# A change to a kernel

A Trainium2 kernel in raw Bass. Each change is traced through the code before it is run; then its result is given, and at the end why.

## The inputs

From the reference program:

~~~python
D_MODEL = 1024
BATCH = 1
SEQ = 256
DEPTH = 1
DEC_BATCH = 8
DEC_SEQ = 4
PAST_LEN = 2048
PAGE_SIZE = 128
D_MIX = D_MODEL
GLA_WIDTH = D_MIX // 2
GLA_HEADS = 4
GLA_DV = GLA_WIDTH // GLA_HEADS
GLA_KDIM = GLA_WIDTH // 2
GLA_DK = GLA_KDIM // GLA_HEADS
GLA_LOWRANK = 16
GLA_NORMALIZER = 16.0
HGRN_WIDTH = D_MIX - GLA_WIDTH
HGRN_EXPAND = 128
HGRN_HEADS = HGRN_WIDTH // HGRN_EXPAND
HGRN_DK = HGRN_EXPAND
HGRN_FDIM = HGRN_HEADS * HGRN_DK
HGRN_DV = HGRN_WIDTH // HGRN_HEADS
D_IN = 2 * GLA_KDIM + 2 * GLA_WIDTH + GLA_LOWRANK + 2 * HGRN_FDIM + 2 * HGRN_WIDTH
CHUNK = 64
N_EXPERTS = 32
TOP_K = 4
D_FF = D_MODEL
SWIGLU_LIMIT = 7.0
SWIGLU_ALPHA = 1.702
MOE_BLOCK = 128
PLE_DIM = 256
EPS = 1e-6
kernel_name = 'hymba_gla_hgrn2_moe_ple_step'
_drawn_inputs = setup_inputs
def setup_inputs(seed: int = 0) -> dict:
    key = jax.random.key(seed)
    ks = jax.random.split(key, 25)
    f32 = jnp.float32
    def nrm(k, shape, scale):
        return jax.random.normal(k, shape, f32) * scale
    return {
        'x_prompt': nrm(ks[0], (BATCH, SEQ, D_MODEL), 1.0),
        'x_sample': nrm(ks[1], (DEC_BATCH, DEC_SEQ, D_MODEL), 1.0),
        'p_prompt': nrm(ks[2], (DEPTH, BATCH, SEQ, PLE_DIM), 1.0),
        'p_sample': nrm(ks[3], (DEPTH, DEC_BATCH, DEC_SEQ, PLE_DIM), 1.0),
        'state_gla': nrm(ks[4], (DEPTH, DEC_BATCH, GLA_HEADS, GLA_DK, GLA_DV), 0.5),
        'state_hgrn': nrm(ks[5], (DEPTH, DEC_BATCH, HGRN_HEADS, HGRN_DK, HGRN_DV), 0.5),
        'g_mix': 1.0 + nrm(ks[6], (DEPTH, D_MODEL), 0.1),
        'w_in': nrm(ks[7], (DEPTH, D_MODEL, D_IN), D_MODEL ** -0.5),
        'w_gk2': nrm(ks[8], (DEPTH, GLA_LOWRANK, GLA_KDIM), GLA_LOWRANK ** -0.5),
        'b_gk2': nrm(ks[9], (DEPTH, GLA_KDIM), 0.1),
        'gn_gla': 1.0 + nrm(ks[10], (DEPTH, GLA_DV), 0.1),
        'lb_logits': nrm(ks[11], (DEPTH + 1, HGRN_FDIM), 0.1),
        'gn_hgrn': 1.0 + nrm(ks[12], (DEPTH, HGRN_DV), 0.1),
        'w_out': nrm(ks[13], (DEPTH, D_MIX, D_MODEL), D_MIX ** -0.5),
        'g_ffn': 1.0 + nrm(ks[14], (DEPTH, D_MODEL), 0.1),
        'w_router': nrm(ks[15], (DEPTH, D_MODEL, N_EXPERTS), D_MODEL ** -0.5),
        'b_router': nrm(ks[16], (DEPTH, N_EXPERTS), 0.01),
        'w_gu': nrm(ks[17], (DEPTH, N_EXPERTS, D_MODEL, 2 * D_FF), D_MODEL ** -0.5),
        'b_gu': nrm(ks[18], (DEPTH, N_EXPERTS, 2 * D_FF), 0.02),
        'w_dn': nrm(ks[19], (DEPTH, N_EXPERTS, D_FF, D_MODEL), D_FF ** -0.5),
        'b_dn': nrm(ks[20], (DEPTH, N_EXPERTS, D_MODEL), 0.02),
        'g_ple': 1.0 + nrm(ks[21], (DEPTH, D_MODEL), 0.1),
        'w_ple_gate': nrm(ks[22], (DEPTH, D_MODEL, D_MODEL), D_MODEL ** -0.5),
        'w_ple_proj': nrm(ks[23], (DEPTH, PLE_DIM, D_MODEL), PLE_DIM ** -0.5),
        'g_final': 1.0 + nrm(ks[24], (D_MODEL,), 0.1),
    }
def setup_inputs(seed=0):
    import zlib
    import numpy as np
    out = dict(_drawn_inputs(seed))
    spreads = {}
    factors = {'b_gu': 6.013, 'b_dn': 6.925, 'g_ple': 3.56}
    for name, (base, spread) in spreads.items():
        noise = np.random.default_rng([zlib.crc32(name.encode()), seed]).standard_normal(out[name].shape)
        drawn = base * np.exp(spread * noise) if base else spread * noise
        out[name] = __import__('jax').numpy.asarray(drawn.astype(out[name].dtype))
    for name, factor in factors.items():
        out[name] = (out[name] * factor).astype(out[name].dtype)
    return out
~~~

## The kernel

This version passes the check below. Parts that the changes do not touch are left out, as marked.

~~~python
from contextlib import ExitStack
import concourse.bass as bass
from concourse import mybir
F32 = mybir.dt.float32
I32 = mybir.dt.int32
U32 = mybir.dt.uint32
ALU = mybir.AluOpType
ACT = mybir.ActivationFunctionType
AX_X = mybir.AxisListType.X
P = 128
BANK = 512
EPS = 1e-6
SLOTS = 64
SWIGLU_LIMIT = 7.0
SWIGLU_ALPHA = 1.702
GLA_NORMALIZER = 16.0
CHUNK = 64
class Links:
    def __init__(self, eng, sem, base=0):
        self.eng, self.sem, self.base, self.n = eng, sem, base, 0
    def add(self, ins):
        self.n += 1
        ins.then_inc(self.sem, 1)
    def wait(self):
        self.eng.wait_ge(self.sem, self.base + self.n)
def build(nc, io, out):
    D = io["x_prompt"].shape[2]
    L = io["x_prompt"].shape[1]
    SB, SL = io["x_sample"].shape[:2]
    S = SB * SL
    T = L + S
    E = io["w_router"].shape[2]
    FF = io["w_dn"].shape[2]
    PLE = io["w_ple_proj"].shape[1]
    GH, GK, GV = io["state_gla"].shape[2:]
    HH, HK, HV = io["state_hgrn"].shape[2:]
    RANK = io["w_gk2"].shape[1]
    KD = D // P
    KF = FF // P
    TT = L // P
    NT = TT + 1
    NCH = L // CHUNK
    PAIRS = GH * GK // P
    HEADS = GH + HH
    KU = PAIRS + HH
    TOPK = 4
    BLOCKS = -(-T // SLOTS)
# ... lines 48 to 50 left out
    G = 4
# ... lines 52 to 60 left out
    NG = len(group_cols)
    Z_Q1, Z_K1, Z_Q2, Z_F2, Z_V, Z_I2, Z_G1, Z_G2 = 0, 2, 4, 8, 12, 16, 20, 24
    NZ = NG * G
    WSLOTS = 4
    UNITS = KD + KF // 2
    UCOLS = 2 * FF
    assert 2 * FF == 2 * D
    with ExitStack() as ctx:
        def sb(name, shape, dt=F32):
            return ctx.enter_context(nc.sbuf_tensor(name, shape, dt))
        def sem(name):
            return ctx.enter_context(nc.semaphore(name))
        ring = sb("ring", [P, UNITS * UCOLS])
        at = [0]
        def carve(*dims):
            n = 1
            for d in dims:
                n *= d
            v = ring[:, at[0]:at[0] + n]
            at[0] += n
            if len(dims) == 1:
                return v
            names = "abcd"[:len(dims)]
            return v.rearrange("p (" + " ".join(names) + ") -> p " + " ".join(names),
                               **{k: d for k, d in zip(names, dims)})
# ... lines 86 to 114 left out
        gbuf, ubuf, sbuf, hidT, xrow, yrow = (blk[:, i * bc:(i + 1) * bc] for i in range(6))
# ... lines 116 to 119 left out
        aT = sb("aT", [P, KD, T])
        acc = sb("acc", [P, KD, T])
        s0 = sb("s0", [P, 2, SB, P])
        QUAD = 4
        assert E % QUAD == 0 and KD * QUAD * SLOTS <= min(KD * T, 2 * SB * P)
        xsT = [v[:, 0:KD * QUAD * SLOTS].rearrange("p (c x s) -> p c x s", c=KD, x=QUAD)
               for v in (aT[:].rearrange("p c t -> p (c t)"), s0[:].rearrange("p i b v -> p (i b v)"))]
# ... lines 127 to 132 left out
        smp = sb("smp", [P, 2, P])
        smask = sb("smask", [P, SB])
        squares = tok[:].rearrange("p t d -> p (t d)")[:, 0:KD * T].rearrange("p (c t) -> p c t", t=T)
        pgt = blk[:, 0:2 * T].rearrange("p (i t) -> p i t", t=T)
        fin = blk[:, 2 * T:(2 + KD) * T].rearrange("p (c t) -> p c t", t=T)
        vmask = sb("vmask", [P, 2, SB, P])
        after_v = vmask[:, 1].rearrange("e b v -> e (b v)")
        lgs = after_v[0:E, 0:T]
        gateT = after_v[:, T:2 * T]
        rcol = sb("rcol", [P, NT])
        rinv = sb("rinv", [P, T])
        lnbuf = sb("lnbuf", [P, T])
        ident = sb("ident", [P, P])
        ones = sb("ones", [P, P])
        upper = sb("upper", [P, P])
        reset = sb("reset", [P, T])
        maskf = ring[:, BLOCKS * SLOTS:BLOCKS * SLOTS + P + 32]
        maski = sb("maski", [P, P + 32], I32)
        b_dn = vmask[:, 0].rearrange("e b v -> e (b v)")
        seqmask = sb("seqmask", [32, SB])
        iota_i = ring[:, 0:BLOCKS * SLOTS].bitcast(I32)
        iota1 = sb("iota1", [P, BLOCKS * SLOTS])
        eps = sb("eps", [P, 1])
        NV = 4 * KD + PAIRS + 2 * HH + 2
        vec_rows = sb("vec_rows", [NV, P])
        vecT = sb("vecT", [P, NV])
        V_MIX, V_FFN, V_PLE, V_FIN, V_BGK = 0, KD, 2 * KD, 3 * KD, 4 * KD
        V_LB = V_BGK + PAIRS
        V_GN = V_LB + 2 * HH
        lbt = sb("lbt", [P, 6, HH])
        r1w = sb("r1w", [P, KD, RANK])
        r1T = sb("r1T", [RANK, T])
        gk2 = sb("gk2", [RANK, GH * GK])
        dec = sb("dec", [P, KU, NCH + SB])
        w_rt = sb("w_rt", [P, KD, E])
        b_rt = sb("b_rt", [P, E])
        bgu = sb("bgu", [P, 2 * FF])
        ehot = sb("ehot", [P, SLOTS])
        pT = sb("pT", [P, PLE // P, T])
        w_pp = sb("w_pp", [P, PLE // P, D])
        logit = sb("logit", [P, NT, E])
        top8 = sb("top8", [P, NT, 8])
        idx8 = sb("idx8", [P, NT, 8], U32)
        idxf = sb("idxf", [P, NT, TOPK])
# ... lines 177 to 189 left out
        ps = ctx.enter_context(nc.psum_tensor("ps", [P, 8, BANK], F32))
# ... lines 191 to 204 left out
        bgu_loaded = sem("bgu_loaded")
        bdn_loaded = sem("bdn_loaded")
        gateT_done = sem("gateT_done")
        gateT_copied = sem("gateT_copied")
# ... lines 209 to 258 left out
        h_done = sem("h_done")
# ... lines 260 to 263 left out
        pp_done = sem("pp_done")
        pp_copied = sem("pp_copied")
# ... lines 266 to 273 left out
        pk_ready = sem("pk_ready")
        gate_done = sem("gate_done")
        pk_exp = sem("pk_exp")
        memb_ready = sem("memb_ready")
        rank_done = sem("rank_done")
        cnt_ready = sem("cnt_ready")
        u_loaded = [sem(f"u_loaded{i}") for i in range(UNITS)]
        u_used = sem("u_used")
        sel_ready = sem("sel_ready")
        selg_ready = sem("selg_ready")
        ehot_ready = sem("ehot_ready")
        tok_zeroed = sem("tok_zeroed")
        rows_zeroed = sem("rows_zeroed")
# ... lines 287 to 323 left out
        LOOP_G = 5
        LATE = LOOP_G * G
        LATE_HEADS = (0, 2, 3, 5)
        SQ_LAST = 1 + KD + KD // 2
        SUM_BANK = (7, 0, 5, 5)
        CB_BANK = (6, 7, 4, 5)
        LAST_BANK = (0, 6, 2, 4)
        XG_BANK = (2, 3, 6, 7)
        PAIRS_E = E // 2
        CB_ALL = (PAIRS_E - 1) * (KD // 2)
        U_ALL = E * UNITS
        def unit_src(e, c):
            if c < KD:
                return io["w_gu"][0, e, c * P:(c + 1) * P, :]
            c = 2 * (c - KD)
            return io["w_dn"][0, e, c * P:(c + 2) * P, :].rearrange("(c p) n -> p c n", p=P)
        def unit_dst(c):
            v = ring[:, c * UCOLS:(c + 1) * UCOLS]
            return v if c < KD else v.rearrange("p (c n) -> p c n", c=2)
        def most_rows(eng):
            eng.wait_ge(cnt_ready, 1)
            return eng.value_load(cnt_i[0:1, E:E + 1], min_val=0, max_val=T)
        def overflow_blocks(eng, most, body, after=None):
            n = eng.alloc_register(f"blocks_{eng.engine.name}")
            eng.reg_mov(n, 0)
            with eng.If(most > SLOTS):
                with eng.Fori(0, E) as e:
                    c = eng.value_load(cnt_i[0:1, bass.ds(e, 1)], min_val=0, max_val=T)
                    with eng.Fori(1, BLOCKS) as j:
                        with eng.If(c > j * SLOTS):
                            body(eng.snap(n, min_val=0, max_val=E * BLOCKS), e, j)
                            eng.reg_add(n, n, 1)
                if after:
                    after(eng.snap(n, min_val=1, max_val=E * BLOCKS))
        @block.sync
        def _(sp):
            cols = [(io["w_in"], c0 + j * P) for c0 in group_cols for j in range(G)]
            cols += [(io["w_out"], j * P) for j in range(KD)]
            def load_cols(i):
                w, c0 = cols[i]
                if i >= WSLOTS:
                    last = i - WSLOTS
                    if last < NZ:
                        sp.wait_ge(z_done, last + 1)
                    else:
                        sp.wait_ge(h_done, last - NZ + 1)
                sp.dma_start(wst[:, i % WSLOTS], w[0, :, c0:c0 + P].rearrange("(c p) n -> p c n", p=P)) \
                    .then_inc(w_loaded[i % WSLOTS], 16)
            def state_dram(gla, hgrn, u):
                if u < PAIRS:
                    return gla[0][:, 2 * u:2 * u + 2].rearrange("b h k v -> (h k) b v")
                return hgrn[0][:, u - PAIRS].rearrange("b k v -> k b v")
            def load_state(u):
                sp.dma_start(states[u], state_dram(io["state_gla"], io["state_hgrn"], u)).then_inc(state_loaded[u], 16)
            for i in range(LATE + G):
                load_cols(i)
                if i == NZ // 2:
                    for u in range(2):
                        load_state(u)
            sp.wait_ge(att_done, HEADS)
            for u in range(2, KU):
                load_state(u)
            for i in range(LATE + G, NZ):
# ... lines 387 to 393 left out
                    load_cols(NZ + LATE_HEADS.index(h))
                if h >= GH or h % 2 == 1:
                    u = h // 2 if h < GH else h - GH + PAIRS
                    sp.wait_ge(su_used, h + 1)
                    sp.dma_start(state_dram(out[4], out[5], u), states[u]).then_inc(s0_stored, 16)
            sp.wait_ge(su_done, HEADS)
            sp.dma_start(b_dn[0:E, :], io["b_dn"][0]).then_inc(bdn_loaded, 16)
            sp.wait_ge(o_ready, HEADS)
            sp.wait_ge(sp_stored, 16 * 2)
            sp.wait_ge(s0_stored, 16 * KU)
            for c in range(UNITS):
                if c < KD - WSLOTS:
                    load_cols(NZ + WSLOTS + c)
                sp.dma_start(unit_dst(c), unit_src(0, c)).then_inc(u_loaded[c], 16)
            for e in range(1, E):
                for c in range(UNITS):
                    sp.wait_ge(u_used, (e - 1) * UNITS + c + 1)
                    sp.dma_start(unit_dst(c), unit_src(e, c)).then_inc(u_loaded[c], 16)
            most = most_rows(sp)
            def load_block(n, e, j):
                sp.wait_ge(u_used, U_ALL)
                sp.wait_ge(ov_sel, n * 2 + 1)
                for c in range(UNITS):
                    sp.dma_start(unit_dst(c), unit_src(e, c)).then_inc(u_loaded[c], 16)
            def reload_last(n):
                sp.wait_ge(ov_added, n * KD)
                sp.dma_start(unit_dst(UNITS - 1), unit_src(E - 1, UNITS - 1)).then_inc(u_loaded[UNITS - 1], 16)
            overflow_blocks(sp, most, load_block, reload_last)
            for c in range(KD // 2):
                sp.wait_ge(u_used, U_ALL - UNITS + c + 1)
                sp.dma_start(ring[:, c * UCOLS:(c + 1) * UCOLS].rearrange("p (c n) -> p c n", c=2),
                             io["w_ple_gate"][0, 2 * c * P:(2 * c + 2) * P, :].rearrange("(c p) n -> p c n", p=P)) \
                    .then_inc(pg_loaded, 16)
            for t in range(TT):
                sp.wait_ge(out_copied[t], 1)
                sp.dma_start(out[0][0, t * P:(t + 1) * P, :], tok[:, t, :]).then_inc(out_stored, 16)
            sp.wait_ge(out_copied[TT], 2)
# ... lines 431 to 433 left out
        def _(pool):
# ... lines 435 to 444 left out
            pool.affine_select(out=ident[:], in_=ident[:], compare_op=ALU.not_equal, fill=1.0, base=0,
                               pattern=[[-1, P]], channel_multiplier=1).then_inc(consts_ready, 1)
            pool.dma_start(bgu[0:E, :], io["b_gu"][0]).then_inc(bgu_loaded, 16)
            pool.affine_select(out=upper[:], in_=ones[:], compare_op=ALU.is_gt, fill=0.0, base=0,
                               pattern=[[1, P]], channel_multiplier=-1).then_inc(consts_ready, 1)
# ... lines 450 to 474 left out
            pool.memset(rankp[:], 0.0).then_inc(rows_zeroed, 1)
            pool.memset(vmask[:], 0.0).then_inc(rows_zeroed, 1)
            pool.wait_ge(rows_zeroed, 2)
            pool.wait_ge(qk_ready, 1)
# ... lines 479 to 492 left out
        def _(act):
# ... lines 494 to 513 left out
            def inv_rms(k):
                act.wait_ge(ss_ready, k + 1)
                to, src = (slice(0, E), slice(E, 2 * E)) if k == 1 else (slice(0, P), slice(0, P))
                lk.add(act.activation(lnbuf[to], ps[src, SUM_BANK[k], 0:T], ACT.Ln, bias=eps[src, 0:1], scale=1.0 / D))
                lk.wait()
                act.activation(rinv[to], lnbuf[to], ACT.Exp, scale=-0.5).then_inc(rinv_ready, 1)
# ... lines 520 to 532 left out
            def copy_groups(g0, g1):
                with act.Fori(g0, g1) as g:
                    for j in range(G):
                        act.wait_ge(z_done, g * G + (j + 1))
                        act.copy(z[:, bass.ds(g * G + j, 1), :], ps[:, j:j + 1, 0:T]).then_inc(z_copied, 1)
# ... lines 538 to 553 left out
            act.wait_ge(z_copied, LATE)
            act.activation(acc[:, 0:G, :], z[:, Z_I2:Z_I2 + G, :], ACT.Sigmoid).then_inc(sig_ready, 1)
            def copy_late(i, bank):
                act.wait_ge(z_done, LATE + i + 1)
                act.copy(z[:, LATE + i, :], ps[:, bank, 0:T]).then_inc(z_copied, 1)
            for i in range(G):
                copy_late(i, (6, 7, 0, 1)[i])
            act.wait_ge(z_copied, LATE + G)
            act.wait_ge(v_ready, 1)
            act.activation(acc[:, 0:G, :], z[:, Z_G1:Z_G1 + G, :], ACT.Sigmoid).then_inc(sig_ready, 1)
            def heads_rinv(i):
                act.wait_ge(oss_ready, 4 * (i + 1))
                a = osq[:, 4 * i:4 * (i + 1), :]
                lk.add(act.activation(a, ps[:, 0:4, 0:T], ACT.Ln, bias=eps[:, 0:1], scale=1.0 / P))
                lk.wait()
                act.activation(a, a, ACT.Exp, scale=-0.5).then_inc(orinv_ready, 1)
            for h in range(HEADS):
                act.wait_ge(o_done, h + 1)
                act.copy(o_raw[:, h, :], ps[:, 4, 0:T]).then_inc(o_copied, 1)
                act.activation(osq[:, h, :], ps[:, 4, 0:T], ACT.Square).then_inc(osq_ready, 1)
                if h in LATE_HEADS:
# ... lines 575 to 585 left out
            act.wait_ge(rc_done, 1)
            act.copy(rcol[:, 0:TT], ps[:, 1, 0:TT * P:P]).then_inc(rc_copied, 1)
            act.copy(rcol[0:S, TT:NT], ps[0:S, 1, TT * P:TT * P + 1]).then_inc(rc_copied, 1)
            act.wait_ge(rc_copied, 2)
            for t, (t0, n) in enumerate(tiles):
                act.wait_ge(xn_done, t + 1)
                act.activation(tok[0:n, t, :], ps[0:n, 2 + 2 * t:4 + 2 * t, :].rearrange("p b n -> p (b n)"), ACT.Copy,
                               scale=rcol[0:n, t:t + 1]).then_inc(xn_copied, 1)
            act.wait_ge(pk_ready, 1)
            act.activation(pk[:], pk[:], ACT.Exp).then_inc(pk_exp, 1)
            act.wait_ge(gateT_done, 1)
            act.copy(gateT[0:E, :], ps[0:E, 0, 0:T]).then_inc(gateT_copied, 1)
            def copy_gathered(g, j):
                act.wait_ge(xg_done, QUAD * g + j + 1)
                bank = XG_BANK[j] if g == 0 else 2
                act.copy(xsT[g % 2][:, 2 * j:2 * j + 2].rearrange("p c x s -> p (c x s)"), ps[:, bank, :]).then_inc(xs_copied, 1)
            def copy_rows(e):
                act.wait_ge(u_used, (e + 1) * UNITS)
                to = y2[e // 2 % 2][(e % 2) * SLOTS:(e % 2 + 1) * SLOTS]
                for half in range(2):
                    act.copy(to[:, half * BANK:(half + 1) * BANK], ps[half * SLOTS:(half + 1) * SLOTS, 5, :]).then_inc(yr_copied, 1)
            for j in range(QUAD):
                copy_gathered(0, j)
            for e in range(E):
# ... lines 610 to 613 left out
                act.wait_ge(hT_done, e + 1)
                act.copy(hidT, ps[:, 3, :]).then_inc(hT_copied, 1)
                if e + QUAD < E:
                    copy_gathered(e // QUAD + 1, e % QUAD)
                if e % 2 == 1:
                    act.wait_ge(st_done, e // 2 + 1)
                    act.copy(selT[:], ps[:, 3, 0:T]).then_inc(st_copied, 1)
                if e < KD:
                    act.wait_ge(pp_done, e + 1)
                    act.copy(acc[:, e, :], ps[:, 4, 0:T]).then_inc(pp_copied, 1)
            copy_rows(E - 1)
            most = most_rows(act)
            def extra_block(n, e, j):
                act.wait_ge(ov_xs_done, n + 1)
                act.copy(xrow, ps[:, 2, :]).then_inc(ov_xs_copied, 1)
                act.wait_ge(ov_xT_done, n + 1)
                act.copy(xsel, ps[:, 3, :]).then_inc(ov_xT_copied, 1)
                act.wait_ge(ov_gate, n + 1)
                act.activation(sbuf, gbuf, ACT.Sigmoid, scale=SWIGLU_ALPHA).then_inc(ov_sig, 1)
                act.wait_ge(ov_hT_done, n + 1)
                act.copy(hidT, ps[:, 4, :]).then_inc(ov_hT_copied, 1)
                act.wait_ge(ov_st_done, n + 1)
                act.copy(selT1, ps[:, 4, 0:T]).then_inc(ov_st_copied, 1)
                act.wait_ge(ov_y_done, n + 1)
                act.copy(yrow, ps[:, 5, :]).then_inc(ov_y_copied, 1)
                act.wait_ge(ov_added, n * KD + KD)
            overflow_blocks(act, most, extra_block)
# ... lines 641 to 653 left out
            act.wait_ge(rc_done, 2)
            act.copy(rcol[:, 0:TT], ps[:, 1, 0:TT * P:P]).then_inc(rc_copied, 1)
            act.copy(rcol[0:S, TT:NT], ps[0:S, 1, TT * P:TT * P + 1]).then_inc(rc_copied, 1)
            act.wait_ge(rc_copied, 4)
            act.activation(tok[:, 0, :], ps[:, 6:8, :].rearrange("p b n -> p (b n)"), ACT.Copy, scale=rcol[:, 0:1]) \
                .then_inc(out_copied[0], 1)
            act.activation(tok[0:S, TT, 0:BANK], ps[0:S, 4, :], ACT.Copy, scale=rcol[0:S, TT:NT]).then_inc(out_copied[TT], 1)
        @block.tensor
        def _(pe):
            def mm(o, lhsT, rhs, start, stop):
                return pe.matmul(o, lhsT, rhs, start=start, stop=stop, skip_group_check=True)
            pe.wait_ge(consts_ready, 2)
# ... lines 666 to 673 left out
            def project_chunk(j, a):
                for c in range(KD):
                    if a is acc and j == 0:
                        pe.wait_ge(xg0_ready, c + 1)
                    ins = mm(ps[:, j, 0:T], wst[:, j, c, :], a[:, c, :], c == 0, c == KD - 1)
                ins.then_inc(z_done, 1)
# ... lines 680 to 712 left out
            def project_late(i, bank):
                pe.wait_ge(w_loaded[i % G], 16 * (LOOP_G + i // G + 1))
                for c in range(KD):
                    ins = mm(ps[:, bank, 0:T], wst[:, i % G, c, :], aT[:, c, :], c == 0, c == KD - 1)
                ins.then_inc(z_done, 1)
# ... lines 718 to 760 left out
            def unit(h):
                return h // 2 if h < GH else h - GH + PAIRS
            def q_decayed(h):
                return qb_pad[:, unit(h), h % 2, :] if h < GH else e_b[:, unit(h), :]
# ... lines 765 to 774 left out
            def head_sums(h):
                pe.wait_ge(osq_ready, h + 1)
                if h == 0:
                    pe.wait_ge(smp_ready, 2)
                if h == 4:
                    pe.wait_ge(orinv_ready, 1)
                mm(ps[:, h % 4, 0:T], ones[:], osq[:, h, :], True, True).then_inc(oss_ready, 1)
# ... lines 782 to 810 left out
            def stream_chunk(c):
                pe.wait_ge(sq_ready, 1 + c + 1)
                pe.wait_ge(xg_ready, c + 1)
                ins = mm(ps[E:2 * E, SUM_BANK[1], 0:T], ones[:, 0:E], squares[:, c, :], c == 0, c == KD - 1)
                if c == KD - 1:
                    ins.then_inc(ss_ready, 1)
                ins = mm(ps[0:E, 1, 0:T], w_rt[:, c, :], aT[:, c, :], c == 0, c == KD - 1)
                if c == KD - 1:
                    ins.then_inc(lg_done, 1)
            def project_out(c, h0, h1):
                for h in range(h0, h1):
                    ins = mm(ps[:, 4 + c % 4, 0:T], wst[:, (NZ + c) % WSLOTS, h, :], acc[:, h, :], h == 0, h == HEADS - 1)
                return ins
# ... lines 824 to 851 left out
            def rinv_columns(bank):
                for t, (t0, n) in enumerate(tiles):
                    ins = pe.transpose(ps[0:n, bank, t * P:t * P + E], rinv[0:E, t0:t0 + n], ident[0:E, 0:E])
                ins.then_inc(rc_done, 1)
# ... lines 856 to 869 left out
            ins.then_inc(gateT_done, 1)
            pe.wait_ge(gateT_copied, 1)
            pe.wait_ge(xn_copied, NT)
            pe.wait_ge(bdn_loaded, 16)
            pe.wait_ge(bgu_loaded, 16)
            pe.wait_ge(tok_zeroed, 2)
            pe.wait_ge(rows_zeroed, 2)
            def halves(bank, lhsT, rhs0, rhs1, start, stop):
                mm(ps[0:SLOTS, bank, :], lhsT, rhs0, start, stop)
                return mm(ps[SLOTS:P, bank, :], lhsT, rhs1, start, stop)
            def gather_chunk(g, c):
                j = c // 2
                if c % 2 == 0:
                    if g:
                        pe.wait_ge(xs_copied, QUAD * g + j)
                    if j == 0:
                        pe.wait_ge(sel_ready, g + 1)
# ... lines 887 to 893 left out
            def combine(p, c, bank):
                ins = mm(ps[:, bank, 0:T], y2[p % 2][:, c * P:(c + 1) * P], selT[:], True, p > 0)
                if p == 0:
                    ins = mm(ps[:, bank, 0:T], b_dn[:, c * P:(c + 1) * P], gateT, False, True)
                return ins
            def combine_half(p, half):
                pe.wait_ge(yr_copied, 4 * p + 4)
                pe.wait_ge(st_copied, p + 1)
                if 4 * p + 2 * half:
                    pe.wait_ge(rows_added, 4 * p + 2 * half)
                if half:
                    pe.wait_ge(yr_copied, 4 * p + 6)
                for i in (2, 3, 0, 1):
                    ins = combine(p, 4 * half + i, CB_BANK[i])
                    if i % 2:
                        ins.then_inc(cb_done, 1)
            def bias(e):
                pe.wait_ge(ehot_ready, e + 1)
                for b in range(2):
                    halves(b, ehot[:], bgu[:, b * FF:b * FF + BANK], bgu[:, b * FF + BANK:(b + 1) * FF], True, False)
            def gate_up(e, c):
                pe.wait_ge(u_loaded[c], 16 * e + 16)
                if e % QUAD == 0 and c % 2 == 0:
                    pe.wait_ge(xs_copied, e + c // 2 + 1)
                for b in range(2):
                    w0 = c * UCOLS + b * FF
                    ins = halves(b, xsT[e // QUAD % 2][:, c, e % QUAD, :], ring[:, w0:w0 + BANK], ring[:, w0 + BANK:w0 + FF],
                                 False, c == KD - 1)
                ins.then_inc(u_used, 1)
            for c in range(4):
                gather_chunk(0, c)
            for e in range(E):
                g, j = e // QUAD, e % QUAD
# ... lines 927 to 944 left out
                pe.wait_ge(hT_copied, e + 1)
                if e:
                    pe.wait_ge(yr_copied, 2 * e)
                if e >= 2:
                    pe.wait_ge(rows_added, 2 * (e - 2) + 1)
                for c in range(KF // 2):
                    pe.wait_ge(u_loaded[KD + c], 16 * e + 16)
                    for k in range(2):
                        kc = 2 * c + k
                        x0 = (kc % (KF // 2)) * P + (kc // (KF // 2)) * SLOTS
                        w0 = (KD + c) * UCOLS + k * D
                        ins = halves(5, hidT[:, x0:x0 + SLOTS], ring[:, w0:w0 + BANK], ring[:, w0 + BANK:w0 + D],
                                     kc == 0, kc == KF - 1)
                    ins.then_inc(u_used, 1)
                    if c == 1 and e % 2 == 1:
                        pe.wait_ge(selg_ready, g + 1)
                        for t, (t0, m) in enumerate(tiles):
                            ins = pe.transpose(ps[:, 3, t0:t0 + m], selg[0:m, t, j - 1:j + 1, :].rearrange("p a s -> p (a s)"),
                                               ident[0:m, 0:m])
                        ins.then_inc(st_done, 1)
                    if c == 2 and e < KD:
                        if e:
                            pe.wait_ge(pp_copied, e)
                        for k in range(PLE // P):
                            ins = mm(ps[:, 4, 0:T], w_pp[:, k, e * P:(e + 1) * P], pT[:, k, :], k == 0, k == PLE // P - 1)
                        ins.then_inc(pp_done, 1)
                if e < KD:
                    pe.wait_ge(pp_copied, e + 1)
            most = most_rows(pe)
            def extra_block(n, e, j):
                pe.wait_ge(yr_copied, 2 * E)
                pe.wait_ge(st_copied, PAIRS_E)
                pe.wait_ge(rows_added, CB_ALL)
                pe.wait_ge(ov_sel, n * 2 + 1)
                for t, (t0, m) in enumerate(tiles):
                    ins = halves(2, sel[0:m, t, 0, :], tok[0:m, t, 0:D // 2], tok[0:m, t, D // 2:D], t == 0, t == NT - 1)
                ins.then_inc(ov_xs_done, 1)
                for b in range(2):
                    halves(b, ehot[:], bgu[:, b * FF:b * FF + BANK], bgu[:, b * FF + BANK:(b + 1) * FF], True, False)
                pe.wait_ge(ov_xs_copied, n + 1)
                for c in range(KD // 2):
                    ins = pe.transpose(ps[:, 3, c * P:(c + 1) * P], xrow[:, c * P:(c + 1) * P], ident[:])
                ins.then_inc(ov_xT_done, 1)
                pe.wait_ge(ov_xT_copied, n + 1)
                for c in range(KD):
                    x0 = (c % (KD // 2)) * P + (c // (KD // 2)) * SLOTS
                    pe.wait_ge(u_loaded[c], n * 16 + (16 * E + 16))
                    for b in range(2):
                        w0 = c * UCOLS + b * FF
                        ins = halves(b, xsel[:, x0:x0 + SLOTS], ring[:, w0:w0 + BANK], ring[:, w0 + BANK:w0 + FF], False, c == KD - 1)
                ins.then_inc(ov_gu_done, 1)
                pe.wait_ge(ov_hid, n + 1)
                for c in range(KF // 2):
                    ins = pe.transpose(ps[:, 4, c * P:(c + 1) * P], ubuf[:, c * P:(c + 1) * P], ident[:])
                ins.then_inc(ov_hT_done, 1)
                pe.wait_ge(ov_hT_copied, n + 1)
                pe.wait_ge(ov_sel, n * 2 + 2)
                for t, (t0, m) in enumerate(tiles):
                    ins = pe.transpose(ps[:, 4, t0:t0 + m], selg[0:m, t, 0:2, :].rearrange("p a s -> p (a s)"), ident[0:m, 0:m])
                ins.then_inc(ov_st_done, 1)
                for c in range(KF // 2):
                    pe.wait_ge(u_loaded[KD + c], n * 16 + (16 * E + 16))
                    for k in range(2):
                        kc = 2 * c + k
                        x0 = (kc % (KF // 2)) * P + (kc // (KF // 2)) * SLOTS
                        w0 = (KD + c) * UCOLS + k * D
                        ins = halves(5, hidT[:, x0:x0 + SLOTS], ring[:, w0:w0 + BANK], ring[:, w0 + BANK:w0 + D],
                                     kc == 0, kc == KF - 1)
                ins.then_inc(ov_y_done, 1)
                pe.wait_ge(ov_st_copied, n + 1)
                pe.wait_ge(ov_y_copied, n + 1)
                for c in range(KD):
                    if c:
                        pe.wait_ge(ov_added, n * KD + c)
                    r = slice((c // (KD // 2)) * SLOTS, (c // (KD // 2) + 1) * SLOTS)
                    x0 = (c % (KD // 2)) * P
                    mm(ps[:, 6, 0:T], yrow[r, x0:x0 + P], selT1[r, :], True, True).then_inc(ov_cb_done, 1)
                pe.wait_ge(ov_added, n * KD + KD)
            overflow_blocks(pe, most, extra_block)
# ... lines 1024 to 1030 left out
            def final_chunk(c):
                if c == 0:
                    pe.wait_ge(rinv_ready, 3)
                pe.wait_ge(sq_ready, SQ_LAST + c + 1)
                ins = mm(ps[:, SUM_BANK[3], 0:T], ones[:], squares[:, c, :], c == 0, c == KD - 1)
                if c == KD - 1:
                    ins.then_inc(ss_ready, 1)
                pe.wait_ge(fin_ready, c + 1)
                for t, (t0, n) in enumerate(tiles):
                    if t < TT or c < KD // 2:
                        b = (6, 2, 4)[t] + c // 4
                        pe.transpose(ps[0:n, b, (c % 4) * P:(c % 4 + 1) * P], fin[:, c, t0:t0 + n], ident[:])
            pe.wait_ge(pg_loaded, 16 * (KD // 2))
            pe.wait_ge(rows_added, CB_ALL + 1)
            for c in range(KD):
                if c >= 2:
                    pe.wait_ge(pg_scaled, c - 1)
                for i in range(KD):
                    k = i
                    if c == 0:
                        pe.wait_ge(xg_ready, KD + i + 1)
                    ins = mm(ps[:, c % 2, 0:T], ring[:, k * D + c * P:k * D + (c + 1) * P], aT[:, k, :], i == 0, i == KD - 1)
                ins.then_inc(pg_done, 1)
                if c == 0:
                    pe.wait_ge(sq_ready, SQ_LAST)
                    for k in range(KD):
                        ins = mm(ps[:, SUM_BANK[2], 0:T], ones[:], squares[:, k, :], k == 0, k == KD - 1)
                    ins.then_inc(ss_ready, 1)
# ... lines 1059 to 1068 left out
        def _(dve):
# ... lines 1070 to 1076 left out
            for c in range(KD):
                if c % 2 == 0:
                    dve.wait_ge(xT_copied_a, c // 2 + 1)
                else:
                    dve.wait_ge(xT_copied_v, c // 2 + 1)
                dve.tensor_scalar(acc[:, c, :], hT[:, c, :], vecT[:, V_MIX + c:V_MIX + c + 1], None, ALU.mult).then_inc(xg0_ready, 1)
            l0, l1 = vecT[:, V_LB:V_LB + HH], vecT[:, V_LB + HH:V_LB + 2 * HH]
            lk.add(dve.tensor_tensor(lbt[:, 0], l0, l1, ALU.max))
# ... lines 1085 to 1089 left out
            for c in range(KD):
                dve.tensor_tensor(aT[:, c, :], acc[:, c, :], rinv[:], ALU.mult).then_inc(norm_ready, 1)
            for j in range(G):
                dve.wait_ge(z_done, j + 1)
# ... lines 1094 to 1126 left out
            def by_chunk(a):
                return ((a[:, :, 0:L].rearrange("p u (n c) -> p u n c", c=CHUNK), NCH, CHUNK),
                        (a[:, :, L:T].rearrange("p u (n c) -> p u n c", c=SL), SB, SL))
# ... lines 1130 to 1209 left out
            def sample_state(h):
                u = h // 2 if h < GH else h - GH + PAIRS
                st = states[u]
                if h >= GH or h % 2 == 0:
                    lk.add(dve.tensor_tensor(st, st, dec[:, u, NCH:NCH + SB].unsqueeze(2).to_broadcast([P, SB, P]), ALU.mult))
                    lk.wait()
                r = slice((h % 2) * GK, (h % 2 + 1) * GK) if h < GH else slice(0, P)
                dve.wait_ge(su_done, h + 1)
                src = ps[r, 6:8, :].rearrange("p b (s v) -> p (b s) v", v=P)
                dve.tensor_tensor(st[r], st[r], src, ALU.add).then_inc(su_used, 1)
            def head_norm(h):
                dve.wait_ge(orinv_ready, h // 4 + 1)
                gn = vecT[:, V_GN + (h >= GH):V_GN + (h >= GH) + 1]
                lk.add(dve.scalar_tensor_tensor(o_raw[:, h, :], o_raw[:, h, :], gn, osq[:, h, :], ALU.mult, ALU.mult))
                lk.wait()
                dve.tensor_tensor(acc[:, h, :], o_raw[:, h, :], z[:, Z_G1 + h, :], ALU.mult).then_inc(o_ready, 1)
# ... lines 1226 to 1287 left out
            def select(g):
                dve.tensor_tensor(sel[:], iota1[:, 0:SLOTS].unsqueeze(1).unsqueeze(1).to_broadcast([P, NT, QUAD, SLOTS]),
                                  rankp[:, :, g * QUAD:(g + 1) * QUAD].unsqueeze(3).to_broadcast([P, NT, QUAD, SLOTS]),
                                  ALU.is_equal).then_inc(sel_ready, 1)
            def hot(e):
                dve.tensor_copy(ehot[:], ident[:, e:e + 1].to_broadcast([P, SLOTS])).then_inc(ehot_ready, 1)
            def add_half(p, half):
                k = 4 * p + 2 * half
                if k:
                    dve.wait_ge(rows_added, k)
                dve.wait_ge(cb_done, k + 1)
                a = hT[:, 4 * half + 2:4 * half + 4, :]
                dve.tensor_tensor(a, a, ps[:, CB_BANK[2]:CB_BANK[2] + 2, 0:T], ALU.add).then_inc(rows_added, 1)
                dve.wait_ge(cb_done, k + 2)
                a = hT[:, 4 * half:4 * half + 2, :]
                dve.tensor_tensor(a, a, ps[:, CB_BANK[0]:CB_BANK[0] + 2, 0:T], ALU.add).then_inc(rows_added, 1)
# ... lines 1304 to 1334 left out
            def extra_block(n, e, j):
                dve.wait_ge(selg_ready, E // QUAD)
                dve.wait_ge(hid_ready, E)
                dve.wait_ge(rows_added, CB_ALL)
                dve.wait_ge(st_done, PAIRS_E)
                slot = iota1[:, bass.ds(j * SLOTS, SLOTS)]
                dve.tensor_tensor(sel[:, :, 0, :], slot.unsqueeze(1).to_broadcast([P, NT, SLOTS]),
                                  rankp[:, :, bass.ds(e, 1)].to_broadcast([P, NT, SLOTS]), ALU.is_equal).then_inc(ov_chain, 1)
                dve.wait_ge(ov_chain, n * 4 + 1)
                dve.tensor_copy(ehot[:], ident[:, bass.ds(e, 1)].to_broadcast([P, SLOTS])).then_inc(ov_sel, 1)
                for a, b, m in ((0, TT, P), (TT, NT, S)):
                    ins = dve.tensor_tensor(selg[0:m, a:b, 0:2, :], sel[0:m, a:b, 0, :].unsqueeze(2).to_broadcast([m, b - a, 2, SLOTS]),
                                            gate_e[0:m, a:b, bass.ds(e, 1)].unsqueeze(2).to_broadcast([m, b - a, 2, SLOTS]),
                                            ALU.mult)
                ins.then_inc(ov_sel, 1)
                dve.wait_ge(ov_gu_done, n + 1)
                dve.tensor_scalar(gbuf, ps[:, 0, :], SWIGLU_LIMIT, None, ALU.min).then_inc(ov_gate, 1)
                dve.tensor_scalar(ubuf, ps[:, 1, :], -SWIGLU_LIMIT, SWIGLU_LIMIT, ALU.max, ALU.min).then_inc(ov_chain, 1)
                dve.wait_ge(ov_chain, n * 4 + 2)
                dve.scalar_tensor_tensor(ubuf, ubuf, 1.0, gbuf, ALU.add, ALU.mult).then_inc(ov_chain, 1)
                dve.wait_ge(ov_chain, n * 4 + 3)
                dve.wait_ge(ov_sig, n + 1)
                dve.tensor_tensor(ubuf, ubuf, sbuf, ALU.mult).then_inc(ov_hid, 1)
                for c in range(KD):
                    dve.wait_ge(ov_cb_done, n * KD + (c + 1))
                    dve.tensor_tensor(hT[:, c, :], hT[:, c, :], ps[:, 6, 0:T], ALU.add).then_inc(ov_added, 1)
                dve.wait_ge(ov_added, n * KD + KD)
                dve.wait_ge(ov_sel, n * 2 + 2)
                dve.nop().then_inc(ov_chain, 1)
                dve.wait_ge(ov_chain, n * 4 + 4)
# ... lines 1365 to 1374 left out
            def finish(c):
                dve.wait_ge(pg_sig, c + 1)
                lk.add(dve.tensor_tensor(pgt[:, c % 2], pgt[:, c % 2], acc[:, c, :], ALU.mult))
                lk.wait()
                dve.tensor_tensor(hT[:, c, :], hT[:, c, :], pgt[:, c % 2], ALU.add).then_inc(h3_ready, 1)
                dve.wait_ge(h3_ready, c + 1)
                dve.tensor_scalar(fin[:, c, :], hT[:, c, :], vecT[:, V_FIN + c:V_FIN + c + 1], None, ALU.mult) \
                    .then_inc(fin_ready, 1)
# ... lines 1383 to 1393 left out
_INS = ["x_prompt", "x_sample", "p_prompt", "p_sample", "state_gla", "state_hgrn", "g_mix", "w_in", "w_gk2", "b_gk2",
        "gn_gla", "lb_logits", "gn_hgrn", "w_out", "g_ffn", "w_router", "b_router", "w_gu", "b_gu", "w_dn", "b_dn",
        "g_ple", "w_ple_gate", "w_ple_proj", "g_final"]
def kernel(**inputs):
# ... lines 1398 to 1401 left out
    arrays, io = {}, {}
    for name in _INS:
        a = np.ascontiguousarray(inputs[name])
        arrays[f"in_{name}"] = a
        io[name] = nc.dram_tensor(f"in_{name}", a.shape, mybir.dt.from_np(a.dtype), kind="ExternalInput").ap()
# ... lines 1407 to 1409 left out
    out = [nc.dram_tensor(f"out_{i}", tuple(s), F32, kind="ExternalOutput").ap() for i, s in enumerate(shapes)]
# ... lines 1411 to 1414 left out
~~~

## The check

Each version is built for the chip and then run in the instruction-level simulator with its race detector on. The run must end, and the outputs must be finite and agree with the reference within bounds. A version can fail by a data race, a semaphore race, a deadlock, NaN or inf, wrong values, a read of memory that it has not written, or a refusal by the build. The simulator fills memory that was never written with NaN and refuses most reads of bytes that still belong to an earlier tile.

## Change 1, to the kernel above

~~~diff
--- before.py
+++ after.py
@@ -136,19 +136,16 @@
         pgt = blk[:, 0:2 * T].rearrange("p (i t) -> p i t", t=T)
         fin = blk[:, 2 * T:(2 + KD) * T].rearrange("p (c t) -> p c t", t=T)
         vmask = sb("vmask", [P, 2, SB, P])
-        after_v = vmask[:, 1].rearrange("e b v -> e (b v)")
-        lgs = after_v[0:E, 0:T]
-        gateT = after_v[:, T:2 * T]
         rcol = sb("rcol", [P, NT])
         rinv = sb("rinv", [P, T])
         lnbuf = sb("lnbuf", [P, T])
+        lgs = lnbuf[0:E, :]
         ident = sb("ident", [P, P])
         ones = sb("ones", [P, P])
         upper = sb("upper", [P, P])
         reset = sb("reset", [P, T])
         maskf = ring[:, BLOCKS * SLOTS:BLOCKS * SLOTS + P + 32]
         maski = sb("maski", [P, P + 32], I32)
-        b_dn = vmask[:, 0].rearrange("e b v -> e (b v)")
         seqmask = sb("seqmask", [32, SB])
         iota_i = ring[:, 0:BLOCKS * SLOTS].bitcast(I32)
         iota1 = sb("iota1", [P, BLOCKS * SLOTS])
@@ -167,6 +164,8 @@
         w_rt = sb("w_rt", [P, KD, E])
         b_rt = sb("b_rt", [P, E])
         bgu = sb("bgu", [P, 2 * FF])
+        b_dn = bgu[E:2 * E, 0:D]
+        gateT = bgu[E:2 * E, D:D + T]
         ehot = sb("ehot", [P, SLOTS])
         pT = sb("pT", [P, PLE // P, T])
         w_pp = sb("w_pp", [P, PLE // P, D])
@@ -277,7 +276,7 @@
         memb_ready = sem("memb_ready")
         rank_done = sem("rank_done")
         cnt_ready = sem("cnt_ready")
-        u_loaded = [sem(f"u_loaded{i}") for i in range(UNITS)]
+        u_loaded = [sem(f"u_loaded{i}") for i in range(UNITS + 2)]
         u_used = sem("u_used")
         sel_ready = sem("sel_ready")
         selg_ready = sem("selg_ready")
@@ -337,9 +336,33 @@
                 return io["w_gu"][0, e, c * P:(c + 1) * P, :]
             c = 2 * (c - KD)
             return io["w_dn"][0, e, c * P:(c + 2) * P, :].rearrange("(c p) n -> p c n", p=P)
+        slots = [ring[:, c * UCOLS:(c + 1) * UCOLS] for c in range(UNITS)]
+        slots.append(vmask[:].rearrange("p i b v -> p (i b v)"))
+        slots.append(acc[:].rearrange("p c t -> p (c t)")[:, 0:UCOLS])
+        V_SLOT, A_SLOT = UNITS, UNITS + 1
+        PP0 = E - KD
+        slot_of, before, turn = [], [], []
+        queue = [(i, None) for i in range(UNITS + 2)]
+        for u in range(U_ALL):
+            i, prev = queue.pop(0)
+            if i == A_SLOT and u >= (PP0 - 2) * UNITS:
+                i, prev = queue.pop(0)
+            turn.append(slot_of.count(i) + 1)
+            slot_of.append(i)
+            before.append(prev)
+            queue.append((i, u))
+        last_use = {i: u for u, i in enumerate(slot_of)}
+        assert last_use[A_SLOT] < PP0 * UNITS
+        pg_slots = sorted((i for i in range(UNITS)), key=lambda i: last_use[i])[0:KD // 2]
+        def weights(e, c):
+            return slots[slot_of[e * UNITS + c]]
+        def wait_weights(eng, e, c):
+            u = e * UNITS + c
+            eng.wait_ge(u_loaded[slot_of[u]], 16 * turn[u])
+        def as_unit(v, c):
+            return v if c < KD else v.rearrange("p (c n) -> p c n", c=2)
         def unit_dst(c):
-            v = ring[:, c * UCOLS:(c + 1) * UCOLS]
-            return v if c < KD else v.rearrange("p (c n) -> p c n", c=2)
+            return as_unit(slots[c], c)
         def most_rows(eng):
             eng.wait_ge(cnt_ready, 1)
             return eng.value_load(cnt_i[0:1, E:E + 1], min_val=0, max_val=T)
@@ -377,6 +400,9 @@
                 sp.dma_start(states[u], state_dram(io["state_gla"], io["state_hgrn"], u)).then_inc(state_loaded[u], 16)
             for i in range(LATE + G):
                 load_cols(i)
+                if i == G:
+                    sp.wait_ge(bgu_loaded, 16)
+                    sp.dma_start(b_dn, io["b_dn"][0]).then_inc(bdn_loaded, 16)
                 if i == NZ // 2:
                     for u in range(2):
                         load_state(u)
@@ -397,18 +423,20 @@
                     sp.wait_ge(su_used, h + 1)
                     sp.dma_start(state_dram(out[4], out[5], u), states[u]).then_inc(s0_stored, 16)
             sp.wait_ge(su_done, HEADS)
-            sp.dma_start(b_dn[0:E, :], io["b_dn"][0]).then_inc(bdn_loaded, 16)
             sp.wait_ge(o_ready, HEADS)
             sp.wait_ge(sp_stored, 16 * 2)
             sp.wait_ge(s0_stored, 16 * KU)
             for c in range(UNITS):
                 if c < KD - WSLOTS:
                     load_cols(NZ + WSLOTS + c)
-                sp.dma_start(unit_dst(c), unit_src(0, c)).then_inc(u_loaded[c], 16)
-            for e in range(1, E):
-                for c in range(UNITS):
-                    sp.wait_ge(u_used, (e - 1) * UNITS + c + 1)
-                    sp.dma_start(unit_dst(c), unit_src(e, c)).then_inc(u_loaded[c], 16)
+                sp.dma_start(unit_dst(c), unit_src(0, c)).then_inc(u_loaded[slot_of[c]], 16)
+            for u in range(UNITS, U_ALL):
+                e, c = u // UNITS, u % UNITS
+                if u == A_SLOT:
+                    sp.wait_ge(h_done, KD)
+                if before[u] is not None:
+                    sp.wait_ge(u_used, before[u] + 1)
+                sp.dma_start(as_unit(weights(e, c), c), unit_src(e, c)).then_inc(u_loaded[slot_of[u]], 16)
             most = most_rows(sp)
             def load_block(n, e, j):
                 sp.wait_ge(u_used, U_ALL)
@@ -420,8 +448,8 @@
                 sp.dma_start(unit_dst(UNITS - 1), unit_src(E - 1, UNITS - 1)).then_inc(u_loaded[UNITS - 1], 16)
             overflow_blocks(sp, most, load_block, reload_last)
             for c in range(KD // 2):
-                sp.wait_ge(u_used, U_ALL - UNITS + c + 1)
-                sp.dma_start(ring[:, c * UCOLS:(c + 1) * UCOLS].rearrange("p (c n) -> p c n", c=2),
+                sp.wait_ge(u_used, last_use[pg_slots[c]] + 1)
+                sp.dma_start(slots[pg_slots[c]].rearrange("p (c n) -> p c n", c=2),
                              io["w_ple_gate"][0, 2 * c * P:(2 * c + 2) * P, :].rearrange("(c p) n -> p c n", p=P)) \
                     .then_inc(pg_loaded, 16)
             for t in range(TT):
@@ -594,7 +622,7 @@
             act.wait_ge(pk_ready, 1)
             act.activation(pk[:], pk[:], ACT.Exp).then_inc(pk_exp, 1)
             act.wait_ge(gateT_done, 1)
-            act.copy(gateT[0:E, :], ps[0:E, 0, 0:T]).then_inc(gateT_copied, 1)
+            act.copy(gateT, ps[0:E, 0, 0:T]).then_inc(gateT_copied, 1)
             def copy_gathered(g, j):
                 act.wait_ge(xg_done, QUAD * g + j + 1)
                 bank = XG_BANK[j] if g == 0 else 2
@@ -618,9 +646,9 @@
                 if e % 2 == 1:
                     act.wait_ge(st_done, e // 2 + 1)
                     act.copy(selT[:], ps[:, 3, 0:T]).then_inc(st_copied, 1)
-                if e < KD:
-                    act.wait_ge(pp_done, e + 1)
-                    act.copy(acc[:, e, :], ps[:, 4, 0:T]).then_inc(pp_copied, 1)
+                if e >= PP0:
+                    act.wait_ge(pp_done, e - PP0 + 1)
+                    act.copy(acc[:, e - PP0, :], ps[:, 4, 0:T]).then_inc(pp_copied, 1)
             copy_rows(E - 1)
             most = most_rows(act)
             def extra_block(n, e, j):
@@ -912,12 +940,12 @@
                 for b in range(2):
                     halves(b, ehot[:], bgu[:, b * FF:b * FF + BANK], bgu[:, b * FF + BANK:(b + 1) * FF], True, False)
             def gate_up(e, c):
-                pe.wait_ge(u_loaded[c], 16 * e + 16)
+                wait_weights(pe, e, c)
                 if e % QUAD == 0 and c % 2 == 0:
                     pe.wait_ge(xs_copied, e + c // 2 + 1)
                 for b in range(2):
-                    w0 = c * UCOLS + b * FF
-                    ins = halves(b, xsT[e // QUAD % 2][:, c, e % QUAD, :], ring[:, w0:w0 + BANK], ring[:, w0 + BANK:w0 + FF],
+                    w, w0 = weights(e, c), b * FF
+                    ins = halves(b, xsT[e // QUAD % 2][:, c, e % QUAD, :], w[:, w0:w0 + BANK], w[:, w0 + BANK:w0 + FF],
                                  False, c == KD - 1)
                 ins.then_inc(u_used, 1)
             for c in range(4):
@@ -948,12 +976,12 @@
                 if e >= 2:
                     pe.wait_ge(rows_added, 2 * (e - 2) + 1)
                 for c in range(KF // 2):
-                    pe.wait_ge(u_loaded[KD + c], 16 * e + 16)
+                    wait_weights(pe, e, KD + c)
                     for k in range(2):
                         kc = 2 * c + k
                         x0 = (kc % (KF // 2)) * P + (kc // (KF // 2)) * SLOTS
-                        w0 = (KD + c) * UCOLS + k * D
-                        ins = halves(5, hidT[:, x0:x0 + SLOTS], ring[:, w0:w0 + BANK], ring[:, w0 + BANK:w0 + D],
+                        w, w0 = weights(e, KD + c), k * D
+                        ins = halves(5, hidT[:, x0:x0 + SLOTS], w[:, w0:w0 + BANK], w[:, w0 + BANK:w0 + D],
                                      kc == 0, kc == KF - 1)
                     ins.then_inc(u_used, 1)
                     if c == 1 and e % 2 == 1:
@@ -962,14 +990,15 @@
                             ins = pe.transpose(ps[:, 3, t0:t0 + m], selg[0:m, t, j - 1:j + 1, :].rearrange("p a s -> p (a s)"),
                                                ident[0:m, 0:m])
                         ins.then_inc(st_done, 1)
-                    if c == 2 and e < KD:
-                        if e:
-                            pe.wait_ge(pp_copied, e)
+                    if c == 2 and e >= PP0:
+                        i = e - PP0
+                        if i == 0:
+                            pe.wait_ge(u_used, last_use[A_SLOT] + 1)
                         for k in range(PLE // P):
-                            ins = mm(ps[:, 4, 0:T], w_pp[:, k, e * P:(e + 1) * P], pT[:, k, :], k == 0, k == PLE // P - 1)
+                            ins = mm(ps[:, 4, 0:T], w_pp[:, k, i * P:(i + 1) * P], pT[:, k, :], k == 0, k == PLE // P - 1)
                         ins.then_inc(pp_done, 1)
-                if e < KD:
-                    pe.wait_ge(pp_copied, e + 1)
+                if e >= PP0:
+                    pe.wait_ge(pp_copied, e - PP0 + 1)
             most = most_rows(pe)
             def extra_block(n, e, j):
                 pe.wait_ge(yr_copied, 2 * E)
@@ -988,7 +1017,7 @@
                 pe.wait_ge(ov_xT_copied, n + 1)
                 for c in range(KD):
                     x0 = (c % (KD // 2)) * P + (c // (KD // 2)) * SLOTS
-                    pe.wait_ge(u_loaded[c], n * 16 + (16 * E + 16))
+                    pe.wait_ge(u_loaded[c], n * 16 + 16 * (turn[last_use[c]] + 1))
                     for b in range(2):
                         w0 = c * UCOLS + b * FF
                         ins = halves(b, xsel[:, x0:x0 + SLOTS], ring[:, w0:w0 + BANK], ring[:, w0 + BANK:w0 + FF], False, c == KD - 1)
@@ -1003,7 +1032,7 @@
                     ins = pe.transpose(ps[:, 4, t0:t0 + m], selg[0:m, t, 0:2, :].rearrange("p a s -> p (a s)"), ident[0:m, 0:m])
                 ins.then_inc(ov_st_done, 1)
                 for c in range(KF // 2):
-                    pe.wait_ge(u_loaded[KD + c], n * 16 + (16 * E + 16))
+                    pe.wait_ge(u_loaded[KD + c], n * 16 + 16 * (turn[last_use[KD + c]] + 1))
                     for k in range(2):
                         kc = 2 * c + k
                         x0 = (kc % (KF // 2)) * P + (kc // (KF // 2)) * SLOTS
@@ -1049,7 +1078,7 @@
                     k = i
                     if c == 0:
                         pe.wait_ge(xg_ready, KD + i + 1)
-                    ins = mm(ps[:, c % 2, 0:T], ring[:, k * D + c * P:k * D + (c + 1) * P], aT[:, k, :], i == 0, i == KD - 1)
+                    ins = mm(ps[:, c % 2, 0:T], slots[pg_slots[k // 2]][:, (k % 2) * D + c * P:(k % 2) * D + (c + 1) * P], aT[:, k, :], i == 0, i == KD - 1)
                 ins.then_inc(pg_done, 1)
                 if c == 0:
                     pe.wait_ge(sq_ready, SQ_LAST)
~~~

### Trace

1. The hunks, in order.
- `after_v`, `gateT` and `b_dn` leave `vmask`; `lgs` becomes `lnbuf[0:E, :]`.
- `b_dn = bgu[E:2 * E, 0:D]` and `gateT = bgu[E:2 * E, D:D + T]` are added.
- `u_loaded` grows to `UNITS + 2` semaphores.
- `slots` gains all of `vmask` (V_SLOT) and the first UCOLS columns of `acc` (A_SLOT); `slot_of`, `before`, `turn`, `last_use`, `pg_slots` are computed.
- SP: the `b_dn` load moves to `i == G` behind `bgu_loaded`; the unit loop uses the new tables and `h_done`; `w_ple_gate` loads go to `pg_slots`.
- ACT: the `gateT` copy targets the new view; the `pp` copies move to `e >= PP0`.
- PE: `gate_up` and the down projection use `weights`; the `pp` matmuls move to `e >= PP0`; overflow waits use `turn`; the gate matmul reads `pg_slots`.

2. Constants. D = FF = 1024, KD = KF = 8, T = 288, E = 32, UNITS = 8 + 4 = 12, UCOLS = 2048, U_ALL = 384, V_SLOT = 12, A_SLOT = 13, PP0 = 24. `vmask` holds 2·8·128 = 2048 columns, exactly one unit. `acc` holds 8·288 = 2304, enough for 2048. `gateT` ends at column 1312 of 2048. No SBUF tensor is added.

3. The slot queue. For u < 264 the slot is u % 14, and `before[u] = u - 14` from u = 14. A_SLOT serves u = 13, 27, …, 251; u = 265 would be next, but 265 ≥ (24 − 2)·12 = 264, so the entry is popped and dropped. `last_use[13]` = 251 < 288 and the assert holds. At u = 265 slot 0 follows with `before` = 252; the period is then 13, slot = (u − 265) % 13, and u = 383 gets slot 118 % 13 = 1. The last thirteen units 371…383 take slots 2…12, 0, 1, so `pg_slots` = [2, 3, 4, 5] with waits `u_used` ≥ 372…375. PE increments `u_used` once per unit in unit order, and the Trainium skill ("TensorE: Matmul & The Clock Gate") states that matmuls end in program order, so `before[u] + 1` frees the right slot. Each slot keeps its own semaphore, and the next load into it needs the previous use, so `16 * turn[u]` is met by one DMA only.

4. Can the `vmask` slot be loaded too early? Unit 12 has `before` None. SP has passed `sp.wait_ge(su_done, HEADS)` and `sp.wait_ge(o_ready, HEADS)`. The old `b_dn` DMA into `vmask[:, 0]` stood behind `su_done` alone, and the memset of `vmask` precedes `qk_ready` work on Pool. The readers of `vmask` are left out; the printed waits put the load after the last head.

5. The `acc` slot. Unit 13 waits on `sp.wait_ge(h_done, KD)`, since `u == A_SLOT` is 13. `project_out` is the printed reader of `acc[:, h, :]`, and `load_cols` uses `h_done` as the count of finished `w_out` columns, so KD covers all eight. Later, ACT writes `acc[:, e - PP0, :]` after `pp_done`, which follows `pe.wait_ge(u_used, 252)` at e = 24. That closes the overwrite of weights. The removed `pe.wait_ge(pp_copied, e)` is covered by the end-of-expert `pe.wait_ge(pp_copied, e - PP0 + 1)`. Bank 4 is also `CB_BANK[2]`; the calls of `combine_half` are left out, and the printed `rows_added` wait at `e >= 2` held for experts 2 to 7 in the same pattern.

6. The moved `b_dn` load. It writes partitions 32–63 of `bgu`, after `bgu_loaded` ≥ 16. The Pool DMA writes `bgu[0:E, :]`, and the wait also puts the load behind whatever Pool had waited for before that DMA in the omitted lines. PE still waits `bdn_loaded` ≥ 16. No cycle shows: Pool's DMA precedes its printed waits.

7. Does `bias` suffer from the new contents of `bgu`? It contracts `ehot[:]` against all 128 partitions of `bgu`. `ehot` is `ident[:, e:e + 1]` with e < 32, so rows 32–63 are multiplied by zero, and `b_dn` and `gateT` are finite. ACT's write of `gateT` is ordered by `pe.wait_ge(gateT_copied, 1)`, printed ahead of the expert loop. The sum is unchanged.

8. The `gateT` copy reads `ps[0:E, 0, 0:T]` and writes partitions 32–63. `inv_rms(1)` has the opposite shift, from `slice(E, 2 * E)` to `slice(0, E)`, and `copy_rows` shifts by 64. Start partition 32 is a quadrant start; the Trainium skill does not say more on ScalarE shifts, so a refusal here stays a small open risk.

9. Is the `combine` matmul pair still one accumulation? For p = 0 the first matmul is `mm(ps[:, bank, 0:T], y2[0][:, c*P:(c+1)*P], selT[:], True, False)`, contraction over 128 partitions at tile row 0. The second is `mm(ps[:, bank, 0:T], b_dn[:, c*P:(c+1)*P], gateT, False, True)`. Before, both operands were 128-partition views of `vmask` with zeroed rows. Now both have 32 partitions starting at 32: shapes [32, 128] and [32, 288], matching start partitions, tile position (32, 0), which is legal, and the product is the same sum over 32 experts. But the second matmul now runs as a 32-row tile at row 32, straight after a full-array matmul into the same bank 4, same columns, all four quadrants, with no wait between them. The Trainium skill ("PSUM — Partial Sum Buffer") states that different row tiles may not access one bank at the same time and that software must synchronise them; its measured case is row tiles of one tiling mode. Here the two modes differ (128 rows, then 32 rows whose row group the first matmul also occupies), and the skill does not say whether that pair overlaps. The next matmul goes to another bank (5, then 6, 7). The question stays open on printed facts. In overflow `extra_block` the row-64 matmul is fenced by `ov_added`, which shows no unfenced counterpart.

10. `lgs` in `lnbuf[0:E]`. `inv_rms(1)` writes `lnbuf[0:E]` and reads it in the Exp that raises `rinv_ready`. The lines that write and read `lgs` are left out. A writer that scales logits by `rinv` would wait on `rinv_ready`; that cannot be confirmed. `inv_rms(2)` comes after the expert loop.

11. Overflow path. `load_block` writes ring slots 0–11 after `u_used` ≥ 384, and PE waits `16 * (turn[last_use[c]] + 1) + 16n`, the slot's load count plus one per block. `reload_last` puts unit 11 of expert 31 into slot 11, yet unit 383 now lies in slot 1; no printed line reads those weights after the overflow, and slot 11 is not in `pg_slots`. The path needs an expert with over 64 rows against a mean of 288·4/32 = 36, so it is unlikely to run.

12. Final gate matmul. Slot `pg_slots[k // 2]` holds rows 2c and 2c + 1 at columns 0 and D, and the read uses `(k % 2) * D + c * P`. `pg_loaded` ≥ 64 needs all four DMAs.

13. Weighing. No fault is certain. The counts, slots and waits of steps 3 to 7 close. The riskiest new write is the weight DMA into `acc`, closed by `sp.wait_ge(h_done, KD)` and `pe.wait_ge(u_used, last_use[A_SLOT] + 1)`. The open risks are the 32-row matmul into a shared bank in `combine` (step 9) and the `lgs` alias (step 10), either of which would show as a data race. The first matmul occupies every row group, so the pair is not two tiles side by side. The forecast is a pass, with moderate confidence.

Verdict before the run: it passes the check (chance of passing: 60 in 100).

### Result

The version passed the check. It also gave the right result on a Trainium2 chip.

## Why change 1 passed

A near version failed with a semaphore race:

~~~text
SemaphoreRace: PE (I-2499) waits for semaphore $200 u_loaded3 >= 16, which can be met by SP (I-151) (incremented it to 16) and also by SP (I-166) (incremented it to 32): on hardware the wait may pass after either.
~~~

From that version to this one (the hunks that bear on the fault; 5 others are left out):

~~~diff
--- before.py
+++ after.py
@@ -277,5 +277,5 @@
         rank_done = sem("rank_done")
         cnt_ready = sem("cnt_ready")
-        u_loaded = [sem(f"u_loaded{i}") for i in range(UNITS)]
+        u_loaded = [sem(f"u_loaded{i}") for i in range(UNITS + 2)]
         u_used = sem("u_used")
         sel_ready = sem("sel_ready")
@@ -348,4 +348,5 @@
             if i == A_SLOT and u >= (PP0 - 2) * UNITS:
                 i, prev = queue.pop(0)
+            turn.append(slot_of.count(i) + 1)
             slot_of.append(i)
             before.append(prev)
@@ -356,4 +357,7 @@
         def weights(e, c):
             return slots[slot_of[e * UNITS + c]]
+        def wait_weights(eng, e, c):
+            u = e * UNITS + c
+            eng.wait_ge(u_loaded[slot_of[u]], 16 * turn[u])
         def as_unit(v, c):
             return v if c < KD else v.rearrange("p (c n) -> p c n", c=2)
@@ -433,5 +437,5 @@
                 if before[u] is not None:
                     sp.wait_ge(u_used, before[u] + 1)
-                sp.dma_start(as_unit(weights(e, c), c), unit_src(e, c)).then_inc(u_loaded[c], 16)
+                sp.dma_start(as_unit(weights(e, c), c), unit_src(e, c)).then_inc(u_loaded[slot_of[u]], 16)
             most = most_rows(sp)
             def load_block(n, e, j):
@@ -937,5 +941,5 @@
                     halves(b, ehot[:], bgu[:, b * FF:b * FF + BANK], bgu[:, b * FF + BANK:(b + 1) * FF], True, False)
             def gate_up(e, c):
-                pe.wait_ge(u_loaded[c], 16 * e + 16)
+                wait_weights(pe, e, c)
                 if e % QUAD == 0 and c % 2 == 0:
                     pe.wait_ge(xs_copied, e + c // 2 + 1)
~~~

The ring grows from 12 slots to 14, so SP runs further ahead of PE, and the weak place is the semaphore that reports a weight load. The rule comes from the message, and the Trainium skill ("DMA: Bandwidth & Descriptors") states it too: two DMAs in flight on one semaphore can meet a wait for the first of them early; the skill's cure is one semaphore per in-flight slot.

The near version kept `.then_inc(u_loaded[c], 16)`. Unit 3 (e = 0, c = 3) and unit 15 (e = 1, c = 3) both raise `u_loaded3`. Unit 15 lands in slot 1, with `before` = 1, so it waits only for `u_used` ≥ 2. PE need not have passed `pe.wait_ge(u_loaded[c], 16 * e + 16)` for unit 3 by then. The message has I-151 raise `u_loaded3` to 16 and I-166 raise it to 32; units 3 and 15 are the first two loads that SP issues on that semaphore. The near version on a chip: not run. In the original kernel, `sp.wait_ge(u_used, (e - 1) * UNITS + c + 1)` held unit 15 until `u_used` ≥ 4.

This version raises `u_loaded[slot_of[u]]` and waits for `16 * turn[u]`. The second increment of `u_loaded3` now comes from unit 17, slot 3, behind `sp.wait_ge(u_used, before[u] + 1)` = 4. That count comes from matmuls that PE issues only after `wait_weights` for unit 3.

The trace in hindsight. Step 3 decided it: "Each slot keeps its own semaphore, and the next load into it needs the previous use". Its numbers recount: `last_use[13]` = 251, slot 1 for unit 383, `pg_slots` = [2, 3, 4, 5]. Step 13 named the `acc` load as riskiest, not this semaphore.

Steps 4, 5, 6 and 10 rested on left-out lines, as did the unit order of `u_used` in step 3. Step 13's remark on row groups was a guess. The result settles step 8 (no refusal) and shows no reported race in steps 9 and 10; the chip run was right for step 9's pair. No run shows whether the overflow path of step 11 executed.

To carry over. When a weight ring gains slots so that slot and unit index no longer coincide, check that each load semaphore is indexed by slot. For each semaphore on which a wait counts only some of its DMAs, check that the DMA giving the next increment is issued behind a wait that the consumer raises only after passing its wait for the previous one, or behind a wait for the previous DMA's own full count.
